# A change to a kernel

A Trainium2 kernel in Tile. Each change is traced through the code before it is run; then its result is given, and at the end why.

## The inputs

From the reference program:

~~~python
D_MODEL = 1024
BATCH = 1
SEQ = 512
DEPTH = 1
N_MEM = 256
GDN_HEADS = 8
GDN_DK = 128
GDN_DV = 128
GDN_KW = GDN_HEADS * GDN_DK
GDN_VW = GDN_HEADS * GDN_DV
SHORT_CONV = 4
CHUNK = 64
CONV_CH = D_MODEL
CONV_WIDTH = 31
XATTN_HEADS = 4
XATTN_HD = D_MODEL // XATTN_HEADS
D_FF = 2816
QKV_W = 2 * GDN_KW + GDN_VW
IN_SIZES = (QKV_W, GDN_VW, GDN_HEADS, GDN_HEADS, 2 * CONV_CH, 2 * D_MODEL)
IN_WIDTH = QKV_W + GDN_VW + 2 * GDN_HEADS + 2 * CONV_CH + 2 * D_MODEL
DN_ALPHA = (2 * DEPTH) ** 0.25
DN_BETA = (8 * DEPTH) ** -0.25
LN_EPS = 1e-5
RMS_EPS = 1e-6
kernel_name = "hybrid_gdn_conformer_deepnorm_block"
_first_inputs = setup_inputs
_narrow_inputs = setup_inputs
~~~

The reference program's inputs, by name, type and shape:

~~~text
x: float32 [1, 512, 1024]
mem: float32 [1, 256, 1024]
ffn1_wg: float32 [1, 1024, 2816]
ffn1_wu: float32 [1, 1024, 2816]
ffn1_wd: float32 [1, 2816, 1024]
ln1_g: float32 [1, 1024]
ln1_b: float32 [1, 1024]
w_in: float32 [1, 1024, 8208]
gdn_conv_qkv: float32 [1, 4, 3072]
gdn_a_log: float32 [1, 8]
gdn_dt_bias: float32 [1, 8]
gdn_norm_g: float32 [1, 128]
w_gdn_out: float32 [1, 1024, 1024]
conv_dw_w: float32 [1, 31, 1024]
conv_dw_b: float32 [1, 1024]
conv_ln_g: float32 [1, 1024]
conv_ln_b: float32 [1, 1024]
w_conv_out: float32 [1, 1024, 1024]
b_conv_out: float32 [1, 1024]
w_mix_out: float32 [1, 1024, 1024]
ln2_g: float32 [1, 1024]
ln2_b: float32 [1, 1024]
w_xq: float32 [1, 1024, 1024]
w_xkv: float32 [1, 1024, 2048]
w_xo: float32 [1, 1024, 1024]
ln3_g: float32 [1, 1024]
ln3_b: float32 [1, 1024]
ffn2_wg: float32 [1, 1024, 2816]
ffn2_wu: float32 [1, 1024, 2816]
ffn2_wd: float32 [1, 2816, 1024]
ln4_g: float32 [1, 1024]
ln4_b: float32 [1, 1024]
~~~

## The kernel

This version passes the check below. Parts that the changes do not touch are left out, as marked.

~~~python
from contextlib import ExitStack, contextmanager
import numpy as np
import concourse.bass as bass
import concourse.tile as tile
from concourse import mybir
F32 = mybir.dt.float32
F32R = mybir.dt.float32r
AF = mybir.ActivationFunctionType
ALU = mybir.AluOpType
AX = mybir.AxisListType
PSUM = bass.MemoryType.PSUM
DRAM = bass.MemoryType.DRAM
P = 128
SEQ = 512
D = 1024
KT = D // P
# ... lines 17 to 22 stand in the diff
CW = 31
PAD = CW - 1
CPAGE = 544
NCHK = SEQ // P
LATE = 20000
PACE = dict(k=(6.6, 1.6, 4.6, 2.8), i=(37.5, 2, 3, 2, 2.3, 2, 2.5), b=(7.8, 1.25), s=(3.2, 2.1, 2.2, 1.8, 2.4, 2.1, 2.2, 1.5, 1.5, 3), q=(8, 5.5), v=(7.2,))
SLIP = 0
PAIRS = (2, 1)
GLU = 8 - sum(PAIRS)
WB = 4
BANKS = dict(prep=2, inv=1, scan=1)
LN_EPS = 1e-5
RMS_EPS = 1e-6
ALPHA = 2.0 ** 0.25
# ... lines 37 to 48 left out
def bc(ap, shape):
    return ap.broadcast_to(shape)
def paced(steps, waits):
    for _, w in zip(steps, waits, strict=True):
        yield w
class Agenda:
    def __init__(self):
        self.now, self.jobs = 0, []
    def start(self, chain):
        self._go([self.now, chain])
    def _go(self, job):
        w = next(job[1], None)
        if w is not None:
            job[0] += w
            self.jobs.append(job)
    def step(self):
        due = [j for j in self.jobs if j[0] <= self.now]
        for j in sorted(due, key=lambda j: j[0]):
            self.jobs.remove(j)
            j[0] = max(j[0], self.now - SLIP)
            self._go(j)
    def finish(self):
        while self.jobs:
# ... lines 72 to 91 stand in the diff
                pl = pool.tile([P, page], F32R, name=f"wl{i}_{j}", tag=tl, bufs=bufs)
            wh, wl = (t[:, j % page:j % page + step] for t in (ph, pl))
            kn.split(wh, wl, w[:, j:j + step])
# ... lines 95 to 104 stand in the diff
    def next(self):
        self.fill(1 + self.depth)
# ... lines 107 to 122 stand in the diff
    def during(self, t):
        if self.to_x and t >= 2:
            self.to_stream(t - 2)
    def after(self, half, t, ps):
        nc = self.kn.nc
        hs = slice(half * 512, (half + 1) * 512)
        r, st = self.rows[t], self.stats[t]
        nc.vector.scalar_tensor_tensor(r[:, hs], r[:, hs], self.scale, ps, op0=ALU.mult, op1=ALU.add)
        nc.vector.bn_stats(st[:, half], r[:, hs])
# ... lines 132 to 148 stand in the diff
        for hf in range(2):
            tp = kn.gp()
            for c in range(4):
# ... lines 152 to 158 stand in the diff
    def __init__(self, kn, hi, lo):
        self.kn, self.hi, self.lo = kn, hi, lo
    def during(self, t):
        pass
    def after(self, half, t, ps):
# ... lines 164 to 182 stand in the diff
        self.mh = self.par[:, NPAR:NPAR + 8]
    def load_consts(self):
        nc = self.nc
        self.in_order(nc.sync.dma_start(self.con, self.a["con"]))
        self.in_order(nc.sync.dma_start(self.par[:, 0:NPAR], self.a["par"]))
        self.zs = []
        for i in range(4):
            z = self.dr.tile([8 * (16 * SEQ + 16)], F32, name=f"zs{i}")
            self.in_order(nc.sync.dma_start(z, self.a["zero"]))
            self.zs.append(z)
        nc.vector.memset(self.mh, -0.5)
    def in_order(self, ins):
        if self.first_loads:
            self.tc.keep_in_program_order(ins)
    def nm(self, s):
        self.n += 1
        return f"{s}_{self.n}"
    def psum(self, tag):
        return self.ps.tile([P, 512], F32, name=self.nm(tag), tag=tag, bufs=self.banks[tag])
    def acc(self):
        return self.accp.tile([P, 512], F32, name=self.nm("acc"), tag="acc", bufs=4)
    def gp(self):
        return self.psum("gp")
    @contextmanager
    def psum_pool(self, name, **banks):
        with self.tc.tile_pool(name=name, bufs=1, space=PSUM, reuse_waits="tile") as self.ps:
            self.banks = banks
            yield
    @contextmanager
    def pages(self, name):
        with self.tc.tile_pool(name=name, bufs=1, reuse_waits="tile") as big, \
                self.tc.tile_pool(name=name + "s", bufs=1, reuse_waits="tile") as small:
            yield big, small
    def split(self, hi, lo, src):
        self.nc.scalar.copy(hi, src)
        self.nc.vector.tensor_tensor(lo, src, hi.bitcast(F32), op=ALU.subtract)
    def pcol(self, c, n=1):
        return self.par[:, c:c + n]
    def pin(self, ins, cols):
        if self.agenda:
            self.tc.keep_in_program_order(ins)
            self.agenda.now += max(cols, P) / 2400
    def mm(self, out, **kw):
        self.pin(self.nc.tensor.matmul(out, **kw), out.shape[-1] * (1 if kw["lhsT"].dtype == F32R else 4))
    def transpose4(self, out, src):
        for c in range(4):
            s = slice(c * P, (c + 1) * P)
            self.pin(self.nc.tensor.transpose(out[:, s], src[:, s], self.ident), 2 * P)
    def a_steps(self, ps, w, xh, xl, lo, hi, nk=KT):
        for k in range(nk):
            wh, wl = w(k * P, (k + 1) * P)
            self.mm(ps[:, lo:hi], lhsT=wh, rhs=xh(k, lo, hi), start=(k == 0), stop=False)
            self.mm(ps[:, lo:hi], lhsT=wl, rhs=xh(k, lo, hi), start=False, stop=False)
            self.mm(ps[:, lo:hi], lhsT=wh, rhs=xl(k, lo, hi), start=False, stop=(k == nk - 1))
            yield k
    def a_mm(self, ps, w, xh, xl, lo, hi, mid=None):
# ... lines 239 to 248 stand in the diff
        self.a_mm(ps, self.W.next(), xh, xl, 0, n)
        return ps
    def a_four_first(self, between):
        xh, xl = self.x_hi, self.x_lo
        ws = [self.W.next() for _ in range(4)]
        ps = [self.acc() for _ in range(4)]
        for i, (p, w) in enumerate(zip(ps, ws)):
            self.a_mm(p, w, xh, xl, 0, 256, between.get(i))
        for p, w in zip(ps, ws):
            self.a_mm(p, w, xh, xl, 256, 512)
        return ps
    def b_mm(self, ps, w, k2, th, tl, first, last):
        wh, wl = w(k2 * 512, (k2 + 1) * 512)
        mm = self.nc.tensor.matmul
        mm(ps, lhsT=th, rhs=wh, start=first, stop=False)
        mm(ps, lhsT=th, rhs=wl, start=False, stop=False)
        mm(ps, lhsT=tl, rhs=wh, start=False, stop=last)
    def b_form(self, nk, hi, lo, ln, nt=NT, tail=4, ahead=None):
        nch = nk // 2
        if ahead:
            self.W.place(nk, *ahead)
        for half in range(2):
            ps = [(self.acc if half == 0 else self.gp)() for _ in range(nt)]
            if half and ahead:
                self.W.fill(nch + ahead[0])
            nt_out = min(nch, tail if half else 1)
            for ci in range(nch - nt_out):
                w = self.W.next()
                for k2 in range(2):
                    k = 2 * ci + k2
                    for t in range(nt):
                        ts = slice(t * P, (t + 1) * P)
                        self.b_mm(ps[t], w, k2, hi(k)[:, ts], lo(k)[:, ts], k == 0, False)
            ws = [self.W.next() for _ in range(nt_out)]
            for t in range(nt):
                ts = slice(t * P, (t + 1) * P)
                for j, w in enumerate(ws):
                    for k2 in range(2):
                        k = 2 * (nch - nt_out + j) + k2
                        self.b_mm(ps[t], w, k2, hi(k)[:, ts], lo(k)[:, ts], k == 0, k == nk - 1)
# ... lines 289 to 307 stand in the diff
                    g, u = self.first[2 * f:2 * f + 2]
                else:
                    g, u = self.a_tile(), self.a_tile()
                s = pool.tile([P, SEQ], F32, name=self.nm("s"), tag="s", bufs=2)
                nc.scalar.activation(s, g, AF.Silu)
                nc.vector.tensor_tensor(s, s, u, op=ALU.mult)
                h = pool.tile([P, SEQ], F32R, name=self.nm("hh"), tag="hh", bufs=FT)
                l = pool.tile([P, SEQ], F32R, name=self.nm("hl"), tag="hl", bufs=FT)
# ... lines 316 to 324 stand in the diff
                self.first = ln.rest()
    def gating(self, mp, ab):
        nc = self.nc
        absb = mp.tile([16, SEQ], F32, name="absb", tag="ug0", bufs=1)
        nc.scalar.copy(absb, ab[0:16, :])
        tp = self.psum("prep")
        for c in range(NCHK):
            nc.tensor.transpose(tp[:, c * 16:(c + 1) * 16], absb[:, c * P:(c + 1) * P], self.ident[0:16, 0:16])
        tv = tp[:, 0:64].rearrange("p (c n) -> p c n", n=16)
        sh = [P, NCHK, HEADS]
        def new(s):
            return self.small.tile(sh, F32, name=self.nm(s), tag=s, bufs=1)
        av, sp, e, d, s, s2, p = (new(x) for x in ("ga", "gsp", "ge", "gd", "gs", "gs2", "gpl"))
        self.beta, self.eg, self.edec, self.egl, self.g = (new(x) for x in ("beta", "eg", "edec", "egl", "g"))
        V = nc.vector
        V.tensor_tensor(av, tv[:, :, 0:8], bc(self.pcol(C_DTB, 8).unsqueeze(1), sh), op=ALU.add)
        nc.scalar.activation(e, av, AF.Abs)
        nc.scalar.activation(e, e, AF.Exp, scale=-1.0)
        V.tensor_scalar(d, e, 2.0, None, op0=ALU.add)
        V.reciprocal(d, d)
        V.tensor_tensor(s, e, d, op=ALU.mult)
        V.tensor_tensor(s2, s, s, op=ALU.mult)
        V.tensor_scalar(p, s2, 1.0 / 15.0, None, op0=ALU.mult)
        for q in (13, 11, 9, 7, 5, 3):
            V.scalar_tensor_tensor(p, p, 1.0 / q, s2, op0=ALU.add, op1=ALU.mult)
        V.scalar_tensor_tensor(p, p, 1.0, s, op0=ALU.add, op1=ALU.mult)
        V.tensor_scalar(sp, av, 0.0, None, op0=ALU.max)
        V.scalar_tensor_tensor(sp, p, 2.0, sp, op0=ALU.mult, op1=ALU.add)
        ea = self.small.tile([P, HEADS], F32, name="ea", tag="ea", bufs=1)
        nc.scalar.activation(ea, self.pcol(C_ALOG, 8), AF.Exp)
        V.scalar_tensor_tensor(self.g, sp, -1.0, bc(ea.unsqueeze(1), sh), op0=ALU.mult, op1=ALU.mult)
        nc.scalar.activation(e, tv[:, :, 8:16], AF.Exp, scale=-1.0)
        V.tensor_scalar(e, e, 1.0, None, op0=ALU.add)
        V.reciprocal(self.beta, e)
        self.gh, self.gl = (self.small.tile(sh, F32R, name=n, tag=n, bufs=1) for n in ("gh", "gl"))
        self.split(self.gh, self.gl, self.g)
        self.later = mp.tile([P, P], F32R, name="later", tag="later", bufs=1)
        nc.scalar.copy(self.later, self.con[:, K_V:K_V + P])
        gf = self.g.rearrange("p c h -> p (c h)")
        cs = self.psum("prep")
        for j, k in enumerate((K_U, K_V, K_ONE)):
            nc.tensor.matmul(cs[:, j * 32:(j + 1) * 32], lhsT=self.con[:, k:k + P], rhs=gf, start=True, stop=True)
        for j, t in enumerate((self.eg, self.edec, self.egl)):
            nc.scalar.activation(t.rearrange("p c h -> p (c h)"), cs[:, j * 32:(j + 1) * 32], AF.Exp)
    def decay(self, mp, h):
        nc = self.nc
        ps = self.psum("prep")
        for i, (eng, g) in enumerate(((nc.vector, self.gh), (nc.vector, self.gl))):
            ug = mp.tile([P, NCHK, P], F32R, name=self.nm("ug"), tag=f"ug{i}", bufs=1)
            eng.tensor_tensor(ug, bc(self.con[:, K_U:K_U + P].unsqueeze(1), [P, NCHK, P]),
                              bc(g[:, :, h:h + 1].bitcast(F32), [P, NCHK, P]), op=ALU.mult)
# ... lines 376 to 379 left out
        nc.gpsimd.tensor_tensor(d3, d3, bc(self.con[:, K_U:K_U + P].unsqueeze(1), [P, NCHK, P]), op=ALU.mult)
        return dd
    def conv4(self, ps, dst, mt):
        nc = self.nc
        w = lambda j: self.pcol(C_SC + 4 * mt + j)
        nc.scalar.activation(dst, ps, AF.Copy, scale=w(3))
        for j in (2, 1, 0):
            o = 3 - j
            nc.vector.scalar_tensor_tensor(dst[:, o:], ps[:, :SEQ - o], w(j), dst[:, o:], op0=ALU.mult, op1=ALU.add)
        nc.scalar.activation(dst, dst, AF.Silu)
    def pool_pin(self, ins):
        if self.agenda:
            self.tc.keep_in_program_order(ins)
# ... lines 393 to 400 left out
    def scaled(self, hp, tag, bufs, src, s):
        t = hp.tile([P, SEQ], F32, name=self.nm(tag), tag=tag, bufs=bufs)
        for c in range(NCHK):
            self.nc.scalar.activation(t[:, c * P:(c + 1) * P], src[:, c * P:(c + 1) * P], AF.Copy, scale=s[:, c:c + 1])
        return t
    def head_k(self, hp, h, ps, dd, st):
# ... lines 407 to 416 left out
        nc.vector.tensor_scalar(rk, rk, RMS_EPS, None, op0=ALU.add)
        self.rsqrt(rk)
        nc.vector.tensor_tensor(skb, rk, self.beta[:, :, h], op=ALU.mult)
        nc.vector.tensor_tensor(skg, skb, self.eg[:, :, h], op=ALU.mult)
        nc.vector.tensor_tensor(skd, rk, self.edec[:, :, h], op=ALU.mult)
        kb = hp.tile([P, SEQ], F32, name=self.nm("kb"), tag="tmp", bufs=4)
        nc.vector.tensor_tensor(kb.rearrange("p (c d) -> p c d", d=P), tk.rearrange("p (c d) -> p c d", d=P),
                                bc(skb.unsqueeze(2), [P, NCHK, P]), op=ALU.mult)
        ktok = hp.tile([P, SEQ], F32, name=self.nm("ktok"), tag="ktok", bufs=3)
        nc.scalar.copy(ktok, tk)
# ... lines 427 to 430 left out
        kbT = hp.tile([P, SEQ], F32, name=self.nm("kbT"), tag="tmp", bufs=4)
        nc.scalar.copy(kbT, tkb)
        d3 = dd.rearrange("p (c i) -> p c i", i=P)
        self.pool_tt(d3, d3, bc(rk.unsqueeze(2), [P, NCHK, P]), ALU.mult)
# ... lines 435 to 437 left out
        for c in range(NCHK):
            s = slice(c * P, (c + 1) * P)
            self.mm(mps[:, s], lhsT=kT[:, s], rhs=kbT[:, s], start=True, stop=True)
        MT = hp.tile([P, SEQ], F32, name=self.nm("MT"), tag="MT", bufs=3)
        nc.vector.tensor_tensor(MT, mps, dd, op=ALU.mult)
# ... lines 443 to 445 left out
        self.pool_tt(bm.rearrange("p (c i) -> p c i", i=P), MT.rearrange("p (c i) -> p c i", i=P),
                     bc(self.con[:, K_M16:K_M16 + P].unsqueeze(1), [P, NCHK, P]), ALU.mult)
        st["bm"] = bm
    def invert_blocks(self, hp, st):
# ... lines 450 to 452 left out
        X = hp.tile([n, B, B], F32, name=self.nm("xb"), tag="xb", bufs=2)
        tmp = hp.tile([n, 64], F32, name=self.nm("xt"), tag="xt", bufs=2)
# ... lines 455 to 472 left out
        for src, tag in ((X, "X"), (XT, "Y")):
# ... lines 474 to 479 left out
    def invert_rest(self, hp, st):
        nc = self.nc
        mm = self.mm
        yield
        X, MT = st["X"], st["MT"]
        Y = st["Y"]
# ... lines 486 to 488 left out
        t1 = self.psum("inv")
        for s in cs:
            mm(t1[:, s], lhsT=bm[:, s], rhs=X[:, s], start=True, stop=True)
        t1s = hp.tile([P, SEQ], F32, name=self.nm("t1"), tag="t1", bufs=2)
# ... lines 493 to 497 left out
        nc.vector.tensor_tensor(X, X, z, op=ALU.subtract)
        nc.vector.transpose(Y, X)
        yield
        G = 32
        g = lambda x, c: x[:, c * G:(c + 1) * G]
        t1 = self.psum("inv")
        t1s = hp.tile([P, SEQ], F32, name=self.nm("t1"), tag="t1", bufs=2)
        lows = [(slice(b, b + G), slice(b + G, b + 2 * G)) for b in (0, 2 * G)]
        for up, lo in lows:
# ... lines 507 to 514 left out
        up, lo = lows[0]
# ... lines 516 to 525 left out
        t1 = self.psum("inv")
# ... lines 527 to 529 left out
        t1s = hp.tile([P, SEQ], F32, name=self.nm("t1"), tag="t1", bufs=2)
# ... lines 531 to 543 left out
        nc.scalar.activation(nwT, nw, AF.Copy, scale=-1.0)
# ... lines 545 to 575 left out
    def scan(self, mp, hp, h, st, ozs):
        nc = self.nc
        mm = self.mm
# ... lines 579 to 637 left out
    def conv_norm(self, mp, cs, t):
        nc = self.nc
        ts = slice(t * P, (t + 1) * P)
        zn = [mp.tile([P, 512], F32, name=self.nm("zn"), tag="a31", bufs=2) for _ in range(2)]
        st = self.small.tile([P, 2, 6], F32, name=self.nm("st"), tag="st", bufs=2)
        mv = self.small.tile([P, 4], F32, name=self.nm("mv"), tag="mv", bufs=2)
        tps = []
        for hf in range(2):
            tp = self.psum("prep")
# ... lines 647 to 653 left out
        for hf in range(2):
# ... lines 655 to 657 left out
        for hf in range(2):
            tp = self.psum(("inv", "scan")[hf])
# ... lines 660 to 665 left out
    def mixers(self, res, dst):
        nc, tc = self.nc, self.tc
        S = 512
        with self.pages("mix") as (mp, self.small), ExitStack() as ctx:
            ctx.enter_context(self.psum_pool("psm", **BANKS))
            self.small.tile([P, 8], F32, name="pad")
# ... lines 672 to 688 left out
            with self.pages("heads") as (hp, self.small2):
                bufs = dict(kT=2, qT=3, ktok=3, MT=3, AT=3, vb=3, X=3, Y=3, tmp=4, z=3, bm=2, t1=2)
                def page(tag, dt=F32):
# ... lines 692 to 696 left out
                def pages(srcs):
                    hi, lo = [], []
                    for s, th, tl in zip(srcs, hi_tags, lo_tags):
                        hi.append(page(th, F32R))
                        lo.append(page(tl, F32R))
                        self.split(hi[-1], lo[-1], s)
                    return hi, lo
# ... lines 704 to 731 left out
                for p in range(HEADS + 2):
# ... lines 733 to 736 left out
                    for _ in range(PAIRS[p] if p < len(PAIRS) else 0):
                        lin = []
                        jobs[1:1] = [lin.append, lambda ps, lin=lin: glu(lin[0], ps)]
                    if p >= 2:
                        jobs.insert(0, lambda ps, p=p: self.head_z(hp, p - 2, ps, sts[p - 2]))
                    for done in jobs:
                        for _ in tile_job(done):
                            agenda.step()
                agenda.finish()
                self.agenda = None
                oh, ol = pages(ozs)
                for t in range(NT):
                    for _ in self.conv_norm(mp, cs, t):
                        for m in (2 * t, 2 * t + 1):
                            ya = self.a_tile(lambda k, a, b: oh[k][:, a:b], lambda k, a, b: ol[k][:, a:b])
                            nc.vector.tensor_tensor(yp[m], yp[m], ya, op=ALU.mult)
                sgc = [gate(t) for t in late]
                ch, cl = pages([c[:, 0:S] for c in cs])
                yh, yl = [], []
                for m in range(8):
                    yc = self.a_tile(lambda k, a, b: ch[k][:, a:b], lambda k, a, b: cl[k][:, a:b])
                    nc.vector.scalar_tensor_tensor(sgc[m], yc, self.pcol(C_BCO + m), sgc[m], op0=ALU.add, op1=ALU.mult)
                    nc.vector.tensor_tensor(yp[m], yp[m], sgc[m], op=ALU.add)
                    h = mp.tile([P, S], F32R, name=self.nm("yh"), tag="dd", bufs=9)
                    l = mp.tile([P, S], F32R, name=self.nm("yl"), tag="c", bufs=8)
                    self.split(h, l, yp[m])
                    yh.append(h)
                    yl.append(l)
            ctx.close()
            with self.psum_pool("psl", gp=4), self.pages("ln2") as (lp, small):
                ln = LayerNorm(self, lp, small, 2, res, ALPHA, LN_EPS, dst, True)
                self.b_form(KT, lambda k: yh[k], lambda k: yl[k], ln)
                self.first = ln.rest()
    def xattn(self, res, dst):
        nc, tc = self.nc, self.tc
        N = NMEM
        with self.psum_pool("psx", gp=4), self.pages("xat") as (xp, small):
            qh, ql = [], []
            def qsplit(ps):
                h = xp.tile([P, SEQ], F32R, name=self.nm("qh"), tag="qh", bufs=8)
                l = xp.tile([P, SEQ], F32R, name=self.nm("ql"), tag="ql", bufs=8)
                self.split(h, l, ps)
                qh.append(h)
                ql.append(l)
            for ps in self.first:
                qsplit(ps)
            for m in range(4, KT):
                qsplit(self.a_tile())
            mh, ml = [], []
            for i in range(4):
# ... lines 787 to 790 left out
                self.split(h, l, ms)
                mh.append(h)
                ml.append(l)
            mhk = lambda k: mh[k // 2][:, (k % 2) * N:(k % 2 + 1) * N]
            mlk = lambda k: ml[k // 2][:, (k % 2) * N:(k % 2 + 1) * N]
            kh = xp.tile([P, KT, N], F32R, name="kh")
            kl = xp.tile([P, KT, N], F32R, name="kl")
            for m in range(KT):
                ps = self.a_tile(lambda k, a, b: mhk(k), lambda k, a, b: mlk(k), N)
                self.split(kh[:, m], kl[:, m], ps[:, 0:N])
            vh = xp.tile([P, 2, D], F32R, name="vh")
            vl = xp.tile([P, 2, D], F32R, name="vl")
            mm = nc.tensor.matmul
            pes, oh, ol = {}, [], []
            def scores(hd):
                pes[hd] = []
                for t in range(NT):
                    ts = slice(t * P, (t + 1) * P)
                    sp = self.acc()
                    for kk in range(2):
                        k = 2 * hd + kk
                        mm(sp[:, 0:N], lhsT=qh[k][:, ts], rhs=kh[:, k], start=(kk == 0), stop=False)
                        mm(sp[:, 0:N], lhsT=qh[k][:, ts], rhs=kl[:, k], start=False, stop=False)
                        mm(sp[:, 0:N], lhsT=ql[k][:, ts], rhs=kh[:, k], start=False, stop=(kk == 1))
                    sm = small.tile([P, 4], F32, name=self.nm("sm"), tag="sm", bufs=8)
                    nc.vector.tensor_reduce(sm[:, 0:1], sp[:, 0:N], axis=AX.X, op=ALU.max)
                    nc.vector.tensor_scalar(sm[:, 1:2], sm[:, 0:1], -1.0 / 16.0, None, op0=ALU.mult)
                    pe = xp.tile([P, N], F32, name=self.nm("pe"), tag="pe", bufs=12)
                    nc.scalar.activation(pe, sp[:, 0:N], AF.Exp, bias=sm[:, 1:2], scale=1.0 / 16.0, accum_out=sm[:, 2:3])
                    nc.vector.reciprocal(sm[:, 3:4], sm[:, 2:3])
                    nc.vector.tensor_scalar(pe, pe, sm[:, 3:4], None, op0=ALU.mult)
                    pes[hd].append(pe)
            def transposed(hd):
                out = []
                pT = [self.gp(), self.gp()]
                for t, pe in enumerate(pes[hd]):
                    for mt in range(2):
                        nc.tensor.transpose(pT[mt][:, t * P:(t + 1) * P], pe[:, mt * P:(mt + 1) * P], self.ident)
                for mt in range(2):
                    h = xp.tile([P, SEQ], F32R, name=self.nm("pth"), tag="mmh", bufs=4)
                    l = xp.tile([P, SEQ], F32R, name=self.nm("ptl"), tag="mml", bufs=4)
                    self.split(h, l, pT[mt])
                    out.append((h, l))
                return out
            def values(hd, pt):
                for f in range(2):
                    fs = slice(hd * 256 + f * P, hd * 256 + (f + 1) * P)
                    op = self.acc()
                    for mt in range(2):
                        h, l = pt[mt]
                        mm(op, lhsT=vh[:, mt, fs], rhs=h, start=(mt == 0), stop=False)
                        mm(op, lhsT=vl[:, mt, fs], rhs=h, start=False, stop=False)
                        mm(op, lhsT=vh[:, mt, fs], rhs=l, start=False, stop=(mt == 1))
                    h = xp.tile([P, SEQ], F32R, name=self.nm("aoh"), tag="qh", bufs=8)
                    l = xp.tile([P, SEQ], F32R, name=self.nm("aol"), tag="ql", bufs=8)
                    self.split(h, l, op)
                    oh.append(h)
                    ol.append(l)
            scores(0)
            self.b_form(KT, mhk, mlk, Keep(self, vh, vl), nt=2, tail=1)
            pts = {}
            for hd in range(1, XH + 2):
                if hd < XH:
                    scores(hd)
                if hd <= XH:
                    pts[hd - 1] = transposed(hd - 1)
                if hd >= 2:
                    values(hd - 2, pts[hd - 2])
            ln = LayerNorm(self, xp, small, 3, res, ALPHA, LN_EPS, dst, True)
            self.b_form(KT, lambda k: oh[k], lambda k: ol[k], ln, ahead=(2, xp, "mmh", "mml", 4))
            self.first = ln.rest()
    def run(self):
# ... lines 863 to 869 stand in the diff
def a_chunks(w):
    k, n = w.shape
    return [np.ascontiguousarray(w[:, m * P:(m + 1) * P].reshape(KT, P, P).transpose(1, 0, 2)).reshape(P, 1024)
            for m in range(n // P)]
def b_chunks(w):
# ... lines 875 to 880 stand in the diff
    con = np.zeros((P, NCON), np.float32)
    i = np.arange(P)
    k, n = i[:, None], i[None, :]
    con[:, K_ID:K_ID + P] = k == n
    con[:, K_U:K_U + P] = k <= n
    con[:, K_V:K_V + P] = k > n
    con[:, K_ONE:K_ONE + P] = 1.0
    con[:, K_M16:K_M16 + P] = (k // 32 == n // 32) & (k // 16 % 2 == 0) & (n // 16 % 2 == 1)
    return con
# ... lines 890 to 902 stand in the diff
    tq, tz, tl, tg, tga, tgc = (a_chunks(m) for m in (qkv, z, lin, gate, ga, gc))
    tab = a_chunks(np.pad(ab, ((0, 0), (0, P - 16))))
    for m in range(GLU):
        if m == 2:
            chunks.extend(tab)
        chunks.extend((tl[m], tg[m]))
    for p in range(HEADS + 2):
        part = [tq[8 + p], tq[p], tq[16 + p]] if p < HEADS else tga[4 * (p - HEADS):4 * (p - HEADS) + 4]
        m = GLU + sum(PAIRS[:p + 1])
        for i in range(PAIRS[p] if p < len(PAIRS) else 0):
            part[1:1] = [tl[m - 1 - i], tg[m - 1 - i]]
        if p >= 2:
            part.insert(0, tz[p - 2])
        chunks.extend(part)
    chunks.extend(a_chunks(w["w_gdn_out"]))
    chunks.extend(tgc)
    chunks.extend(a_chunks(w["w_conv_out"]))
    chunks.extend(b_chunks(w["w_mix_out"]))
    chunks.extend(a_chunks(w["w_xq"]))
    chunks.extend(a_chunks(w["w_xkv"][:, 0:D]))
    chunks.extend(b_chunks(w["w_xkv"][:, D:2 * D]))
    chunks.extend(b_chunks(w["w_xo"]))
    ffn(2)
    par = np.zeros((P, NPAR), np.float32)
    par[:, C_SC:C_SC + 96] = w["gdn_conv_qkv"].reshape(4, 24, P).transpose(2, 1, 0).reshape(P, 96)
    par[:, C_DW:C_DW + 8 * CW] = w["conv_dw_w"].reshape(CW, 8, P).transpose(2, 1, 0).reshape(P, 8 * CW)
# ... lines 929 to 931 left out
    par[:, C_CLB:C_CLB + 8] = tiles_of(w["conv_ln_b"], 8)
    par[:, C_GNG] = w["gdn_norm_g"]
    par[:, C_ALOG:C_ALOG + 8] = w["gdn_a_log"]
    par[:, C_DTB:C_DTB + 8] = w["gdn_dt_bias"]
    x, mem = w["x"][0], w["mem"][0]
    out = {
        "wall": np.stack(chunks),
        "x": np.ascontiguousarray(x),
        "xT": np.ascontiguousarray(x.T.reshape(KT, P, SEQ)),
        "memT": np.ascontiguousarray(mem.T.reshape(4, 2, P, NMEM).transpose(0, 2, 1, 3)).reshape(4, P, 512),
        "con": constants(),
        "par": par,
        "zero": np.zeros(8 * (16 * SEQ + 16), np.float32),
# ... lines 945 to 959 stand in the diff
~~~

## The check

Each version is built for the chip and then run in the instruction-level simulator with its race detector on. The run must end, and the outputs must be finite and agree with the reference within bounds. A version can fail by a data race, a semaphore race, a deadlock, NaN or inf, wrong values, a read of memory that it has not written, or a refusal by the build. The simulator fills memory that was never written with NaN and refuses most reads of bytes that still belong to an earlier tile. Tile gives a tile its slot at its first write; tiles of one tag take their slots in the order in which the code first writes them, while other ready work may be reordered; a deadlock over slots is found when the kernel is built.

## Change 1, to the kernel above

~~~diff
--- before.py
+++ after.py
@@ -17,6 +17,7 @@
 NT = SEQ // P
 DFF = 2816
 FT = DFF // P
+TH = SEQ // 2
 NMEM = 256
 HEADS = 8
 XH = 4
@@ -72,20 +73,19 @@
             self.now = max(self.now, min(j[0] for j in self.jobs))
             self.step()
 class Weights:
-    def __init__(self, kn, n, depth):
-        self.kn, self.n, self.depth = kn, n, depth
+    def __init__(self, kn, seq, depth):
+        self.kn, self.seq, self.n, self.depth = kn, seq, len(seq), depth
         self.made, self.pos, self.tiles, self.places = 0, 0, {}, {}
     def _make(self):
         kn, i = self.kn, self.made
         nc = kn.nc
         w = kn.wp.tile([P, 1024], F32, name=f"w{i}", tag="w", bufs=3)
-        pool, th, tl, bufs = self.places.pop(i, (kn.wp, "wh", "wl", WB))
-        step = 1024 if pool is kn.wp and i else 512
+        pool, th, tl, bufs, page = self.places.pop(i, (kn.wp, "wh", "wl", WB, 1024))
+        step = page if i else 512
         for j in range(0, 1024, 1024 if i else 512):
             s = slice(j, j + (1024 if i else 512))
-            kn.in_order(nc.sync.dma_start(w[:, s], kn.a["wall"][i, :, s]))
+            kn.in_order(nc.sync.dma_start(w[:, s], kn.a["wall"][self.seq[i], :, s]))
         parts = []
-        page = 1024 if pool is kn.wp else 512
         for j in range(0, 1024, step):
             if j % page == 0:
                 ph = pool.tile([P, page], F32R, name=f"wh{i}_{j}", tag=th, bufs=bufs)
@@ -95,10 +95,10 @@
             parts.append((wh, wl))
         self.tiles[i] = lambda s, e: tuple(t[:, s % step:(e - 1) % step + 1] for t in parts[s // step])
         self.made += 1
-    def place(self, first, n, pool, th, tl, bufs):
+    def place(self, first, n, pool, th, tl, bufs, page=512):
         for i in range(self.pos + first, self.pos + first + n):
             assert i >= self.made
-            self.places[i] = (pool, th, tl, bufs)
+            self.places[i] = (pool, th, tl, bufs, page)
     def fill(self, n):
         while self.made < min(self.n, self.pos + n):
             self._make()
@@ -107,16 +107,53 @@
         t = self.tiles.pop(self.pos)
         self.pos += 1
         return t
+class Quads:
+    TAGS = dict(a="wa", b="wb", c="w", d="wd", s="w")
+    def __init__(self, kn, pool, base, lead):
+        self.kn, self.pool, self.base, self.lead = kn, pool, base, lead
+        self.blocks = {}
+    def block(self, j, name):
+        if (j, name) not in self.blocks:
+            kn, tag = self.kn, self.TAGS[name]
+            pool, bufs = (kn.wp, 3) if tag == "w" else (self.pool, 2)
+            t = pool.tile([P, 1024], F32, name=kn.nm("w" + name), tag=tag, bufs=bufs)
+            if name != "s":
+                kn.in_order(kn.nc.sync.dma_start(t, kn.a["wall"][self.base + 4 * j + "abcd".index(name)]))
+            self.blocks[j, name] = t
+        return self.blocks[j, name]
+    def load(self, j, names):
+        for n in names:
+            self.block(j, n)
+    def sums(self, j):
+        g = self.kn.nc.gpsimd
+        a, c, d, s = (self.block(j, n) for n in "acds")
+        g.tensor_tensor(s, c, d, op=ALU.add)
+        g.tensor_tensor(c, a, c, op=ALU.subtract)
+        g.tensor_tensor(a, s, a, op=ALU.subtract)
+    def last_sum(self, j):
+        a, b = self.block(j, "a"), self.block(j, "b")
+        self.kn.nc.gpsimd.tensor_tensor(b, b, a, op=ALU.subtract)
+    def operand(self, j, p):
+        kn = self.kn
+        if p in "12" and j < self.lead:
+            return kn.W.next()
+        src = self.block(j, {"1": "a", "2": "b", "6": "a", "7": "c", "5": "s", "3": "b", "4": "d"}[p])
+        h = kn.wp.tile([P, 1024], F32R, name=kn.nm("qh"), tag="wh", bufs=WB)
+        l = kn.wp.tile([P, 1024], F32R, name=kn.nm("ql"), tag="wl", bufs=WB)
+        kn.split(h, l, src)
+        return lambda s, e: (h[:, s:e], l[:, s:e])
 class LayerNorm:
-    def __init__(self, kn, pool, small, i, res, scale, eps, dst, to_x):
+    def __init__(self, kn, pool, small, i, res, scale, eps, dst, to_x, tags=("lngb", 2, "row")):
         self.kn, self.pool, self.small, self.eps, self.dst, self.to_x = kn, pool, small, eps, dst, to_x
         self.scale = scale
         nc = kn.nc
-        self.gb = pool.tile([P, 2 * D], F32, name=kn.nm("lngb"), tag="lngb", bufs=1)
-        nc.sync.dma_start(self.gb, kn.a[f"ln{i}"])
+        gtag, gbufs, rtag = tags
+        self.g, self.b = (pool.tile([P, D], F32, name=kn.nm("lngb"), tag=gtag, bufs=gbufs) for _ in range(2))
+        nc.sync.dma_start(self.g, kn.a[f"ln{i}"][:, 0:D])
+        nc.sync.dma_start(self.b, kn.a[f"ln{i}"][:, D:2 * D])
         self.rows, self.stats = [], []
         for t in range(NT):
-            r = pool.tile([P, D], F32, name=kn.nm("row"), tag="row", bufs=NT)
+            r = pool.tile([P, D], F32, name=kn.nm("row"), tag=rtag, bufs=NT)
             nc.sync.dma_start(r, res[t * P:(t + 1) * P, :])
             self.rows.append(r)
             self.stats.append(small.tile([P, 2, 6], F32, name=kn.nm("st"), tag="st", bufs=NT))
@@ -132,17 +169,16 @@
         if half:
             self.normalise(t)
     def normalise(self, t):
-        nc, r, gb = self.kn.nc, self.rows[t], self.gb
+        nc, r = self.kn.nc, self.rows[t]
         mv = self.small.tile([P, 4], F32, name=self.kn.nm("mv"), tag="mv", bufs=NT)
         nc.vector.bn_aggr(mv[:, 0:2], self.stats[t])
         nc.vector.tensor_scalar(mv[:, 2:3], mv[:, 1:2], self.eps, None, op0=ALU.add)
         nc.gpsimd.tensor_tensor(mv[:, 3:4], mv[:, 2:3], self.kn.mh[:, 0:1], op=ALU.pow)
         hs = [slice(0, 512), slice(512, D)]
         for s in hs:
-            nc.vector.scalar_tensor_tensor(r[:, s], r[:, s], mv[:, 0:1], gb[:, s], op0=ALU.subtract, op1=ALU.mult)
-        for i, s in enumerate(hs):
-            nc.vector.scalar_tensor_tensor(r[:, s], r[:, s], mv[:, 3:4], gb[:, D + 512 * i:D + 512 * (i + 1)],
-                                           op0=ALU.mult, op1=ALU.add)
+            nc.vector.scalar_tensor_tensor(r[:, s], r[:, s], mv[:, 0:1], self.g[:, s], op0=ALU.subtract, op1=ALU.mult)
+        for s in hs:
+            nc.vector.scalar_tensor_tensor(r[:, s], r[:, s], mv[:, 3:4], self.b[:, s], op0=ALU.mult, op1=ALU.add)
             nc.sync.dma_start(self.dst[t * P:(t + 1) * P, s], r[:, s])
     def to_stream(self, t):
         kn, r = self.kn, self.rows[t]
@@ -152,7 +188,8 @@
                 k = 4 * hf + c
                 kn.nc.tensor.transpose(tp[:, c * P:(c + 1) * P], r[:, k * P:(k + 1) * P], kn.ident)
             ks = slice(4 * hf, 4 * hf + 4)
-            kn.split(kn.xh[:, t, ks, :], kn.xl[:, t, ks, :], tp.rearrange("p (k t) -> p k t", t=P))
+            ts = slice(t % 2 * P, (t % 2 + 1) * P)
+            kn.split(kn.xh[:, t // 2, ks, ts], kn.xl[:, t // 2, ks, ts], tp.rearrange("p (k t) -> p k t", t=P))
     def rest(self):
         return self.kn.a_four_first({2: lambda: self.to_stream(2), 3: lambda: self.to_stream(3)})
 class Keep:
@@ -164,19 +201,19 @@
         s = slice(half * 512, (half + 1) * 512)
         self.kn.split(self.hi[:, t, s], self.lo[:, t, s], ps)
 class Kern:
-    def __init__(self, nc, tc, ctx, a, nchunks):
-        self.nc, self.tc, self.a = nc, tc, a
+    def __init__(self, nc, tc, ctx, a, seq, quads):
+        self.nc, self.tc, self.a, self.quads = nc, tc, a, quads
         lead = ctx.enter_context(tc.tile_pool(name="lead", bufs=1))
         lead.tile([P, 480], F32, name="lead")
         self.wp = ctx.enter_context(tc.tile_pool(name="wp", bufs=1))
         self.cp = ctx.enter_context(tc.tile_pool(name="cp", bufs=1))
         self.accp = ctx.enter_context(tc.tile_pool(name="accp", bufs=1, space=PSUM))
         self.dr = ctx.enter_context(tc.tile_pool(name="dr", bufs=1, space=DRAM))
-        self.W = Weights(self, nchunks, 2)
+        self.W = Weights(self, seq, 2)
         self.n, self.agenda, self.first_loads = 0, None, False
         cp = self.cp
-        self.xh = cp.tile([P, NT, KT, P], F32R, name="xh")
-        self.xl = cp.tile([P, NT, KT, P], F32R, name="xl")
+        self.xh = cp.tile([P, 2, KT, TH], F32R, name="xh")
+        self.xl = cp.tile([P, 2, KT, TH], F32R, name="xl")
         self.con = cp.tile([P, NCON], F32, name="con")
         self.par = cp.tile([P, 512], F32, name="par")
         self.ident = self.con[:, K_ID:K_ID + P]
@@ -239,10 +276,12 @@
         for k in self.a_steps(ps, w, xh, xl, lo, hi):
             if mid and k == KT // 2:
                 mid()
+    def x_part(self, x, k, lo, hi):
+        return x[:, :, k, :] if hi - lo == SEQ else x[:, lo // TH, k, lo % TH:(hi - 1) % TH + 1]
     def x_hi(self, k, lo, hi):
-        return self.xh[:, lo // P:hi // P, k, :]
+        return self.x_part(self.xh, k, lo, hi)
     def x_lo(self, k, lo, hi):
-        return self.xl[:, lo // P:hi // P, k, :]
+        return self.x_part(self.xl, k, lo, hi)
     def a_tile(self, xh=None, xl=None, n=SEQ):
         xh, xl = xh or self.x_hi, xl or self.x_lo
         ps = self.acc()
@@ -289,19 +328,181 @@
                     if half and j == nt_out // 2:
                         ln.during(t)
                 ln.after(half, t, ps[t])
+    def product(self, bank, w, xh, xl, first):
+        for g in range(2):
+            o = bank[:, g * TH:(g + 1) * TH]
+            for k in range(4):
+                wh, wl = w((4 * g + k) * P, (4 * g + k + 1) * P)
+                for n, (a, b) in enumerate(((wh, xh(k)), (wl, xh(k)), (wh, xl(k)))):
+                    self.tc.keep_in_program_order(self.nc.tensor.matmul(
+                        o, lhsT=a, rhs=b, start=(first and g == k == n == 0), stop=False, skip_group_check=True))
+    def stream_blocks(self, pool):
+        nc = self.nc
+        xh, xl = self.xh, self.xl
+        f = {}
+        def load(n, k0, t0, steps=1):
+            f[n] = pool.tile([P, 4, TH], F32, name=f"x{n}", tag="h", bufs=FT // 2)
+            q = 4 // steps
+            for i in range(0, 4, q):
+                self.in_order(nc.sync.dma_start(
+                    f[n][:, i:i + q], self.a["xT"][k0 + i:k0 + i + q, :, t0:t0 + TH].rearrange("k p t -> p k t")))
+        def raw(n, hf, k0, steps=1):
+            q = 4 // steps
+            for i in range(0, 4, q):
+                self.split(xh[:, hf, k0 + i:k0 + i + q], xl[:, hf, k0 + i:k0 + i + q], f[n][:, i:i + q])
+            return lambda k: xh[:, hf, k0 + k], lambda k: xl[:, hf, k0 + k]
+        def two_parts(t):
+            h = pool.tile([P, 4, TH], F32R, name=self.nm("th"), tag="th", bufs=4)
+            l = pool.tile([P, 4, TH], F32R, name=self.nm("tl"), tag="tl", bufs=4)
+            self.split(h, l, t)
+            return lambda k: h[:, k], lambda k: l[:, k]
+        x = {}
+        load("a", 0, 0, 2)
+        self.W.fill(1)
+        x["1"] = raw("a", 0, 0, 2)
+        load("c", 4, 0)
+        self.W.fill(2)
+        x["2"] = raw("c", 0, 4)
+        load("b", 0, TH)
+        load("d", 4, TH)
+        def combine():
+            V, G = nc.vector, nc.gpsimd
+            t1, t2 = (pool.tile([P, 4, TH], F32, name=self.nm("xt"), tag="h", bufs=FT // 2) for _ in range(2))
+            V.tensor_tensor(t1, f["b"], f["a"], op=ALU.subtract)
+            V.tensor_tensor(t2, f["d"], t1, op=ALU.subtract)
+            x["6"] = two_parts(t2)
+            G.tensor_tensor(f["b"], f["d"], f["b"], op=ALU.subtract)
+            x["7"] = two_parts(f["b"])
+            x["5"] = two_parts(t1)
+            x["3"] = raw("d", 1, 4)
+            G.tensor_tensor(f["c"], f["c"], t2, op=ALU.subtract)
+            x["4"] = two_parts(f["c"])
+        return x, combine
+    def gate_up(self, i, pool, x, combine):
+        nc = self.nc
+        n = FT // 2
+        lead = 2
+        order = [(0, "1"), (0, "2"), (1, "1"), (1, "2"), (0, "6"), (0, "7"), (0, "5"), (1, "6"), (0, "3"), (1, "7"),
+                 (0, "4"), (1, "5"), (2, "1"), (1, "3"), (2, "2"), (1, "4")]
+        for j in range(2, n - 2):
+            order += [(j, "6"), (j, "7"), (j, "5"), (j + 1, "1"), (j, "3"), (j + 1, "2"), (j, "4")]
+        j = n - 2
+        order += [(j, "6"), (j, "7"), (j, "5"), (j + 1, "1"), (j, "3"), (j + 1, "2"), (j + 1, "6"), (j + 1, "7"),
+                  (j + 1, "5"), (j, "4"), (j + 1, "3"), (j + 1, "4")]
+        assert len(order) == len(set(order)) == 7 * n
+        at = {jp: s for s, jp in enumerate(order)}
+        q = Quads(self, pool, self.quads[i], lead)
+        ops, hs, X, Y, Z, sv = {}, [], {}, {}, {}, {}
+        def tmp(tag):
+            return pool.tile([P, SEQ], F32, name=self.nm(tag), tag=tag, bufs=2)
+        def add_product(t, o):
+            nc.scalar.activation(t[:, 0:TH], t[:, 0:TH], AF.Silu)
+            nc.vector.tensor_tensor(o, t[:, 0:TH], t[:, TH:SEQ], op=ALU.mult)
+        def ahead(s):
+            for d, what in ((9, "load"), (6, "sums"), (2, "split")):
+                if not s + d < len(order) or s + d < 0:
+                    continue
+                j, p = order[s + d]
+                if what == "load":
+                    if p == "6":
+                        q.load(j, "cd")
+                        if j < lead:
+                            q.load(j, "ab")
+                    elif p in "12" and j >= lead:
+                        q.load(j, "ab"["12".index(p)])
+                elif what == "sums":
+                    if p == "6":
+                        q.sums(j)
+                    elif p == "3":
+                        q.last_sum(j)
+                elif (j, p) not in ops:
+                    ops[j, p] = q.operand(j, p)
+        for s in range(-9, 0):
+            if s == -4:
+                combine()
+            ahead(s)
+        for s, (j, p) in enumerate(order):
+            ahead(s)
+            if p == "1":
+                X[j] = self.acc()
+            elif p == "2":
+                Y[j] = self.gp()
+            elif p == "7":
+                Z[j] = self.gp()
+            self.product({"1": X, "6": X, "5": X, "3": X, "2": Y, "7": Z, "4": Z}[p][j], ops.pop((j, p)), *x[p],
+                         first=(p in "127"))
+            if p == "1":
+                hs.append(pool.tile([P, 2, SEQ], F32, name=self.nm("h"), tag="h", bufs=FT // 2))
+                sv[j, "p"] = tmp("sp")
+                nc.scalar.copy(sv[j, "p"], X[j])
+            elif p == "2":
+                t = sv[j, "p"]
+                nc.vector.tensor_tensor(t, Y[j], t, op=ALU.add)
+                add_product(t, hs[j][:, 0, 0:TH])
+            elif p == "6":
+                sv[j, "u"] = tmp("su")
+                nc.scalar.copy(sv[j, "u"], X[j])
+            elif p == "5":
+                t = tmp("sw")
+                nc.scalar.copy(t, X[j])
+                nc.vector.tensor_tensor(t, Z[j], t, op=ALU.add)
+                add_product(t, hs[j][:, 1, TH:SEQ])
+            elif p == "3":
+                t = pool.tile([P, TH], F32, name=self.nm("s"), tag="s", bufs=2)
+                nc.scalar.activation(t, X[j][:, 0:TH], AF.Silu)
+                nc.vector.tensor_tensor(hs[j][:, 0, TH:SEQ], t, X[j][:, TH:SEQ], op=ALU.mult)
+            elif p == "4":
+                t = sv[j, "u"]
+                nc.vector.tensor_tensor(t, Z[j], t, op=ALU.add)
+                add_product(t, hs[j][:, 1, 0:TH])
+            if self.first_loads and s == 8:
+                self.load_consts()
+                self.first_loads = False
+        return hs
+    def down(self, pool, hs, ln, tail, ahead):
+        if ahead:
+            self.W.place(FT, *ahead)
+        ps = [(self.acc(), self.gp()) for _ in range(NT)]
+        parts = {}
+        def part(k):
+            if k < FT and k not in parts:
+                t = pool.tile([P, 2, SEQ], F32R, name=self.nm("hs"), tag=("wa", "wb", "wd")[k % 3], bufs=2)
+                self.split(t[:, 0], t[:, 1], hs[k // 2][:, k % 2])
+                parts[k] = t
+        def mm(t, half, k, w):
+            ts = slice(t * P, (t + 1) * P)
+            self.b_mm(ps[t][half], w, half, parts[k][:, 0, ts], parts[k][:, 1, ts], k == 0, k == FT - 1)
+        for k in range(FT - tail):
+            for i in range(3):
+                part(k + i)
+            w = self.W.next()
+            for t in range(NT):
+                for half in range(2):
+                    mm(t, half, k, w)
+        for k in range(FT - tail, FT):
+            part(k)
+        if ahead:
+            self.W.fill(tail + ahead[0])
+        ws = [self.W.next() for _ in range(tail)]
+        for t in range(NT):
+            for half in range(2):
+                for j, w in enumerate(ws):
+                    mm(t, half, FT - tail + j, w)
+                if half == 0:
+                    ln.during(t)
+                ln.after(half, t, ps[t][half])
+    def ffn_seven(self, i, res, dst):
+        with self.psum_pool(f"psf{i}", gp=4), self.pages(f"ffn{i}") as (pool, small):
+            self.first_loads = True
+            x, combine = self.stream_blocks(pool)
+            hs = self.gate_up(i, pool, x, combine)
+            ln = LayerNorm(self, pool, small, 1 if i == 1 else 4, res, 2 * ALPHA, 4 * LN_EPS, dst, True,
+                           tags=("tl", 4, "th"))
+            self.down(pool, hs, ln, 4, (4, pool, "h", "h", FT // 2, 1024))
+            self.first = ln.rest()
     def ffn(self, i, first, res, dst, to_x):
         nc, tc = self.nc, self.tc
         with self.psum_pool(f"psf{i}", gp=4), self.pages(f"ffn{i}") as (pool, small):
-            if first:
-                self.first_loads = True
-                for k in range(KT):
-                    if k % 2 == 0:
-                        xs2 = pool.tile([P, D], F32, name=self.nm("xs"), tag="row", bufs=NT)
-                    xs = xs2[:, (k % 2) * SEQ:(k % 2 + 1) * SEQ]
-                    self.in_order(nc.sync.dma_start(xs, self.a["xT"][k]))
-                    if k == 0:
-                        self.W.fill(1)
-                    self.split(self.x_hi(k, 0, SEQ), self.x_lo(k, 0, SEQ), xs.rearrange("p (t c) -> p t c", c=P))
             hh, hl = [], []
             for f in range(FT):
                 if f < 2 and not first:
@@ -316,9 +517,6 @@
                 self.split(h, l, s)
                 hh.append(h)
                 hl.append(l)
-                if f == 2 and first:
-                    self.load_consts()
-                    self.first_loads = False
             ln = LayerNorm(self, pool, small, 1 if i == 1 else 4, res, 2 * ALPHA, 4 * LN_EPS, dst, to_x)
             self.b_form(FT, lambda k: hh[k], lambda k: hl[k], ln, ahead=(4, pool, "hh", "hl", FT) if to_x else None)
             if to_x:
@@ -863,7 +1061,7 @@
         nc = self.nc
         self.zi = 0
         rd = [self.dr.tile([SEQ, D], F32, name=f"res{i}") for i in range(3)]
-        self.ffn(1, True, self.a["x"], rd[0], True)
+        self.ffn_seven(1, self.a["x"], rd[0])
         self.mixers(rd[0], rd[1])
         self.xattn(rd[1], rd[2])
         self.ffn(2, False, rd[2], self.a["out"], False)
@@ -875,6 +1073,16 @@
     k, n = w.shape
     return [np.ascontiguousarray(w[2 * i * P:2 * (i + 1) * P, h * 512:(h + 1) * 512].reshape(2, P, 512).transpose(1, 0, 2)).reshape(P, 1024)
             for h in range(n // 512) for i in range(k // (2 * P))]
+def d_chunks(w):
+    return [np.ascontiguousarray(w[k * P:(k + 1) * P]) for k in range(FT)]
+def quad_chunks(a, b):
+    out = []
+    for j in range(FT // 2):
+        for f, h in ((0, 0), (0, 1), (1, 0), (1, 1)):
+            c = slice((2 * j + f) * P, (2 * j + f + 1) * P)
+            out.append(np.concatenate([m[h * 512:(h + 1) * 512, c].reshape(4, P, P).transpose(1, 0, 2).reshape(P, 512)
+                                       for m in (a, b)], axis=1))
+    return out
 def tiles_of(v, n):
     return np.asarray(v).reshape(n, P).T
 def constants():
@@ -890,13 +1098,16 @@
 def lay_out(inp):
     g = {k: np.asarray(v) for k, v in inp.items()}
     w = {k: (v if k in ("x", "mem") else v[0]) for k, v in g.items()}
-    chunks = []
+    chunks = quad_chunks(w["ffn1_wg"], w["ffn1_wu"])
+    quads = {1: 0}
+    seq = [0, 1, 4, 5]
+    ahead = len(chunks)
     def ffn(n):
         a, b = a_chunks(w[f"ffn{n}_wg"]), a_chunks(w[f"ffn{n}_wu"])
         for p in zip(a, b):
             chunks.extend(p)
         chunks.extend(b_chunks(w[f"ffn{n}_wd"]))
-    ffn(1)
+    chunks.extend(d_chunks(w["ffn1_wd"]))
     win = w["w_in"]
     qkv, z, ab = win[:, 0:3072], win[:, 3072:4096], win[:, 4096:4112]
     lin, gate, ga, gc = (win[:, 4112 + i * 1024:4112 + (i + 1) * 1024] for i in range(4))
@@ -945,15 +1156,15 @@
     }
     for i in range(1, 5):
         out[f"ln{i}"] = np.ascontiguousarray(np.broadcast_to(np.concatenate([w[f"ln{i}_g"], w[f"ln{i}_b"]]), (P, 2 * D)))
-    return out
+    return out, seq + list(range(ahead, len(chunks))), quads
 def kernel(**inputs):
     import concourse.bacc as bacc
     from concourse.bass_utils import run_bass_kernel_spmd
-    arrays = lay_out(inputs)
+    arrays, seq, quads = lay_out(inputs)
     nc = bacc.Bacc("TRN2", target_bir_lowering=False, num_devices=1)
     a = {n: nc.dram_tensor(n, v.shape, mybir.dt.from_np(v.dtype), kind="ExternalInput").ap() for n, v in arrays.items()}
     a["out"] = nc.dram_tensor("out", (SEQ, D), F32, kind="ExternalOutput").ap()
     with tile.TileContext(nc) as tc, ExitStack() as ctx:
-        Kern(nc, tc, ctx, a, arrays["wall"].shape[0]).run()
+        Kern(nc, tc, ctx, a, seq, quads).run()
     r = run_bass_kernel_spmd(nc, [arrays], core_ids=[0])
     return r.results[0]["out"].reshape(1, SEQ, D)
~~~

### Trace

1. The diff, hunk by hunk.
 - `TH = SEQ // 2` is new. `Weights` walks `seq`; `places` entries gain a page.
 - `Quads` is new: four weight blocks per pair, tags `wa`, `wb`, `wd` (2 buffers each) and `w` (3 buffers, shared with `Weights`), operands on `wh`/`wl` (`WB` = 4).
 - `LayerNorm` splits its gain and bias tile in two, with selectable tags.
 - `xh`/`xl` become `[P, 2, KT, TH]`; `to_stream`, `x_hi` and `x_lo` follow.
 - `product`, `stream_blocks`, `gate_up`, `down` and `ffn_seven` are new; `ffn` loses its first-load branch.
 - `lay_out` gains `quad_chunks`, `d_chunks` and `seq = [0, 1, 4, 5]` plus the later chunks.

2. Is the seven-product algebra right? Chunks a, b, c, d are (f0,h0), (f0,h1), (f1,h0), (f1,h1). `sums` gives s = c+d, c' = a−c, a' = s−a; `last_sum` gives b' = b−a'. The stream side gives t1 = xb−xa, t2 = xd−t1, xd−xb, and xc−t2. X collects P1, P6, P5, P3, and Z collects P7 and then the product of d with xc−t2, which carries the minus sign. The four evacuations give C11 (P1+P2), C22 (after "5"), C12 (after "3") and C21 (after "4"). The algebra closes, provided each operand is split from the right version of its block.

3. Do the PSUM flags hold? `start=(first and g == k == n == 0)` is set once per bank. By the Trainium skill's PSUM page it clears the bits of the whole 2 KiB bank on the written quadrants, so the second half, columns 256 to 511, overwrites on its first matmul and adds afterwards. "1", "2" and "7" start X, Y and Z in separate tiles; "6", "5", "3" and "4" only add. This closes.

4. Are the new operands legal? The GpSimd subtracts and adds take only SBUF tiles (`a`, `c`, `d`, `s`, `b`, `f[...]`, `t2`). VectorE reads one PSUM input per instruction in "2", "5" and "4"; in "3" the other input is the SBUF tile `t`. Closed.

5. Is there space? The new pool holds about 24 KiB (`wa`, `wb`, `wd`), 44 (`h`), 32 (`th`, `tl`), 12 (`sp`, `su`, `sw`) and 2 (`s`): 114 KiB. With roughly 83 KiB of persistent pools this stays below the 208 KiB that the SBUF page names, by more than 5 KiB.

6. The order in which tag `w` is first written. `stream_blocks` runs `self.W.fill(1)` and `self.W.fill(2)` with `pos` = 0, so w0 and w1 are made. `gate_up` then calls `ahead(s)` for s = −9 to −1, each call in the order load (s+9), sums (s+6), split (s+2).
 - s = −5: order[4] = (0,"6"), so `q.load(0, "cd")` writes c0 on tag `w`.
 - s = −2, load: order[7] = (1,"6"), so `q.load(1, "cd")` writes c1 on tag `w`.
 - s = −2, sums: order[4] = (0,"6"), so `q.sums(0)` writes s0 on tag `w`.
 - s = −2, split: order[0] = (0,"1") with j < lead, so `kn.W.next()` calls `fill(3)`; `made` is 2, so w2 is made on tag `w`.
 The sequence is w0, w1, c0, c1, s0, w2.

7. Which of the three slots can w2 have? w0 and w1 are released after their splits. c0 takes the third slot, and c1 and s0 take those of w0 and w1. All three slots are then held by c0, c1 and s0. Can one of those be released without w2?
 - c0 is last read by the split of (0,"7"), order[5], emitted at s = 3.
 - s0 is last read by the split of (0,"5"), order[6], emitted at s = 4.
 - c1 is last read by the split of (1,"7"), order[9], emitted at s = 7.

8. Can those splits run ahead of w2? Each writes a `qh` tile under tag `wh`, which `Weights._make` also uses. The first writes on `wh` are wh0, wh1, wh2 (s = −2), wh3 (s = −1), wh4 (s = 0), wh5 (s = 1), then (0,"6") at s = 2, (0,"7") at s = 3 and (0,"5") at s = 4. Tiles of one tag are first written in code order, so the copy into (0,"7")'s `wh` tile comes after the copy into wh2. That copy reads w2, which must be loaded first, and w2's load needs a slot of tag `w`.

9. The cycle: w2's DMA waits for a release of c0, c1 or s0; each release waits for a split that follows wh2 on tag `wh`; wh2 waits for w2's DMA. Does reordering open it? c1 and s0 cannot come after w2, because tag `w` has its own fixed order. Does `operand` use another tag for "7" or "5"? It does not: `tag="wh", bufs=WB` serves every product. Does wh's count of 4 matter? It does not, since the block is order and not capacity. The cycle is closed on every schedule.

10. The remaining places, briefly. In the steady part (2,"1") is order[12] and (2,"6") is order[16]. At s = 10 the loop runs `q.sums(2)` (s+6 = 16) before the split of (2,"1") (s+2 = 12). `sums` overwrites `a` with s−a, so P1 for j = 2 would use the wrong block. The same distance of 4 recurs for j = 3 to 9, and the last pair has 3. That is a second fault, of values, but it needs a run to show. For j < 2 the operands "1" and "2" come from `Weights`, so those are spared.

11. `down`: at its start `pos` = 4 and `made` = 6, and `place(22, 4, ...)` covers 26 to 29, so the assertion holds. The `seq` entries 4 to 25 are the 22 `d_chunks`, whose columns 0 to 511 and 512 to 1023 serve the two halves. `x_part` gives a full-width view of two blocks of 256 and otherwise slices inside one half. These close.

12. Two faults stand. The slot cycle around w2 is certain and is found when the kernel is built, before any value exists; the stale-order fault on block `a` would come only in a run. The forecast is a deadlock over slots.

Verdict before the run: it deadlocks (chance of passing: 3 in 100).

### Result

The version deadlocked.

~~~text
DeadlockException: Deadlock detected!
Tile w2_160 (needed by I-161, InstDMACopy from kernel.py::87) is waiting for a slot of tag 'w' of pool 'wp' (bufs=3); all of that tag's slots are held by wc_15_148, wc_1_116, ws_19_156.
Tile lngb_300_2700 (needed by I-2702, InstDMACopy from kernel.py::152) is waiting for a slot of tag 'tl' of pool 'ffn1' (bufs=4); all of that tag's slots are held by tl_10_134, tl_12_138, tl_14_145, tl_8_129.
Tile row_302_2704 (needed by I-2705, InstDMACopy from kernel.py::157) is waiting for a slot of tag 'th' of pool 'ffn1' (bufs=4); all of that tag's slots are held by th_11_137, th_13_144, th_7_128, th_9_133.
If the tiles on a line above must be live at the same time, raise bufs= for their tag or give some of them another tag.
  line 1167, in kernel: with tile.TileContext(nc) as tc, ExitStack() as ctx:
~~~

## Trying a fix

Steps 6 to 9 found the deadlock: w2_160 waits while wc_1_116, wc_15_148 and ws_19_156 hold the three slots of tag `w`. All lead weights need slots before these, and no prefetched w4 or w5 may intervene. Step 10's late split of block `a` needs mending too.

~~~diff
--- before.py
+++ after.py
@@ -103,6 +103,6 @@
         while self.made < min(self.n, self.pos + n):
             self._make()
-    def next(self):
-        self.fill(1 + self.depth)
+    def next(self, prefetch=True):
+        self.fill(1 + (self.depth if prefetch else 0))
         t = self.tiles.pop(self.pos)
         self.pos += 1
@@ -137,5 +137,5 @@
         kn = self.kn
         if p in "12" and j < self.lead:
-            return kn.W.next()
+            return kn.W.next(prefetch=False)
         src = self.block(j, {"1": "a", "2": "b", "6": "a", "7": "c", "5": "s", "3": "b", "4": "d"}[p])
         h = kn.wp.tile([P, 1024], F32R, name=kn.nm("qh"), tag="wh", bufs=WB)
@@ -366,4 +366,5 @@
         load("b", 0, TH)
         load("d", 4, TH)
+        self.W.fill(4)
         def combine():
             V, G = nc.vector, nc.gpsimd
@@ -400,5 +401,5 @@
             nc.vector.tensor_tensor(o, t[:, 0:TH], t[:, TH:SEQ], op=ALU.mult)
         def ahead(s):
-            for d, what in ((9, "load"), (6, "sums"), (2, "split")):
+            for d, what in ((9, "load"), (4, "sums"), (2, "split")):
                 if not s + d < len(order) or s + d < 0:
                     continue
~~~

Tag `w` now begins w0, w1, w2, w3, c0, c1, s0, s1, and s1 can take c0's slot once (0,"7") is split. No down weight holds a `wh` slot during `gate_up`. At distance 4 every `sums` follows the split of its "1", the last pair included (steps 66 and 67). The pinned early loads whose slot is released by later code, and any fault in `down` that the deadlock hid, remain the risk; passing is more likely than not. Chance of passing: 72 in 100.

The patched version passed the check.

The run confirms the four hunks together; none was tested alone, and the patched version was not run on a chip. The patch cures the slot cycle. It gives up the load of w4 and w5 during `gate_up`, and `sums` has two steps less lead. "All lead weights need slots before these" is too strong: w2 and w3 need only precede s0, since c0 and c1 leave one slot free.

## Why change 1 failed

The rule comes from the check's text: tiles of one tag are first written in code order. A tile therefore cannot wait for a slot whose release, through a second tag, must itself follow that tile. Before the change only `Weights` wrote tag `w`, and each block was split in the same `_make` call that loaded it, so no slot waited for a later operand.

On a chip. The build stops while the instructions are being ordered, so no program exists and nothing reaches a chip.

The trace in hindsight. Steps 6 to 9 decided it, and the run of the failing version bears them out.

Step 5 rested partly on left-out lines: the 114 KiB of the pool recounts, but the persistent total includes `NCON`, whose value is not printed.

Step 10's second fault recounts: at s = 10 `q.sums(2)` precedes the split of (2,"1"), so block a would be overwritten first. No run shows it, since the deadlock came first. The patched version lacks it: with the distance of 4, `q.sums(2)` comes at s = 12, after that split. Its pass does not show how the old order would have ended.

To carry over. When a change makes two producers share a slot tag, list the first writes of that tag in code order, and for each holder find the release that frees it; then check whether that release must follow the waiting tile, through its data or through the order of any other tag, here `wh`. If this holds for every holder, the build finds a deadlock.
